# A change to a kernel

A Trainium2 kernel in Tile. Each change is traced through the code before it is run; then its result is given, and at the end why.

## The inputs

From the reference program:

~~~python
D_MODEL = 1024
BATCH = 1
SEQ = 256
DEPTH = 2
D_MIX = D_MODEL
D_FF = 2816
NSA_HEADS = 8
NSA_KV_GROUPS = 2
NSA_HEAD_DIM = 64
NSA_GROUP_SIZE = NSA_HEADS // NSA_KV_GROUPS
NSA_OUT = NSA_HEADS * NSA_HEAD_DIM
NSA_KV_DIM = NSA_KV_GROUPS * NSA_HEAD_DIM
CMP_BLOCK = 32
CMP_STRIDE = 16
SLC_BLOCK = 64
SLC_TOPK = 8
WINDOW = 512
Q_BLOCK = 128
POOL_WINDOWS = (2, 4, 8, 16)
POOL_GROUPS = 4
POOL_GROUP_DIM = 64
POOL_DIM = POOL_GROUPS * POOL_GROUP_DIM
GLA_HEADS = 4
GLA_KEY_DIM = 32
GLA_VAL_DIM = 64
GLA_GATE_RANK = 16
GLA_TAU = 16.0
GLA_CHUNK = 64
GLA_QK = GLA_HEADS * GLA_KEY_DIM
GLA_OUT = GLA_HEADS * GLA_VAL_DIM
IN_SPLITS = (NSA_OUT, NSA_KV_DIM, NSA_KV_DIM, NSA_KV_DIM, NSA_KV_DIM, NSA_KV_DIM, NSA_KV_DIM,
             3 * NSA_HEADS, POOL_DIM, GLA_QK, GLA_QK, GLA_OUT, GLA_GATE_RANK, GLA_OUT)
D_IN = NSA_OUT + 6 * NSA_KV_DIM + 3 * NSA_HEADS + POOL_DIM + 2 * GLA_QK + 2 * GLA_OUT + GLA_GATE_RANK
ALPHA = (2.0 * DEPTH) ** 0.25
LN_EPS = 1e-5
def setup_inputs(seed: int = 0) -> dict:
    key = jax.random.key(seed)
    ks = jax.random.split(key, 16)
    nrm = lambda k, shape, s: jax.random.normal(k, shape, jnp.float32) * s
    L = DEPTH
    return {
        "x": nrm(ks[0], (BATCH, SEQ, D_MODEL), 1.0),
        "ln_g": 1.0 + nrm(ks[1], (L, 3, D_MODEL), 0.05),
        "ln_b": nrm(ks[2], (L, 3, D_MODEL), 0.01),
        "ffn_wg": nrm(ks[3], (L, 2, D_MODEL, D_FF), D_MODEL ** -0.5),
        "ffn_wu": nrm(ks[4], (L, 2, D_MODEL, D_FF), D_MODEL ** -0.5),
        "ffn_wd": nrm(ks[5], (L, 2, D_FF, D_MODEL), BETA * D_FF ** -0.5),
        "w_in": nrm(ks[6], (L, D_MODEL, D_IN), D_MODEL ** -0.5),
        "w_out": nrm(ks[7], (L, D_MIX, D_MODEL), BETA * D_MIX ** -0.5),
        "cmp_pe": nrm(ks[8], (L, 2, CMP_BLOCK, NSA_HEAD_DIM), 0.1),
        "cmp_w1": nrm(ks[9], (L, 2, CMP_BLOCK * NSA_HEAD_DIM, NSA_HEAD_DIM), (CMP_BLOCK * NSA_HEAD_DIM) ** -0.5),
        "cmp_w2": nrm(ks[10], (L, 2, NSA_HEAD_DIM, NSA_HEAD_DIM), NSA_HEAD_DIM ** -0.5),
        "pool_w": nrm(ks[11], (L, POOL_GROUPS, POOL_GROUP_DIM, POOL_GROUP_DIM), POOL_GROUP_DIM ** -0.5),
        "pool_scale": 1.0 + nrm(ks[12], (L, POOL_DIM), 0.1),
        "gla_wa2": nrm(ks[13], (L, GLA_GATE_RANK, GLA_QK), GLA_GATE_RANK ** -0.5),
        "gla_ba": nrm(ks[14], (L, GLA_QK), 0.1),
        "gla_norm_g": 1.0 + nrm(ks[15], (L, GLA_OUT), 0.05),
    }
def setup_inputs(seed=0):
    import zlib
    import numpy as np
    out = dict(_drawn_inputs(seed))
    spreads = {}
    factors = {'cmp_pe': 5.413, 'gla_wa2': 3.987, 'gla_ba': 8.0, 'gla_norm_g': 7.548}
    for name, (base, spread) in spreads.items():
        noise = np.random.default_rng([zlib.crc32(name.encode()), seed]).standard_normal(out[name].shape)
        drawn = base * np.exp(spread * noise) if base else spread * noise
        out[name] = __import__('jax').numpy.asarray(drawn.astype(out[name].dtype))
    for name, factor in factors.items():
        out[name] = (out[name] * factor).astype(out[name].dtype)
    return out
~~~

## The kernel

This version passes the check below.

~~~python
from contextlib import ExitStack
import numpy as np
import concourse.bass as bass
import concourse.tile as tile
from concourse import mybir
import concourse._compat as _compat
def _warn_once_fixed(msg, *args, **kwargs):
    pass
_compat.warn_once_per_call_stack = _warn_once_fixed
_compat.log.warn_once_per_call_stack = _warn_once_fixed
bass.log.warn_once_per_call_stack = _warn_once_fixed
F32 = mybir.dt.float32
F32R = mybir.dt.float32r
BF16 = mybir.dt.bfloat16
U8 = mybir.dt.uint8
AF = mybir.ActivationFunctionType
ALU = mybir.AluOpType
AX = mybir.AxisListType
L = 2
D = 1024
DFF = 2816
NCH = DFF // 256
ALPHA = (2.0 * L) ** 0.25
LN_EPS = 1e-5
RMS_EPS = 1e-6
BIG = 1e30
GELU_C = 0.7978845608028654
POOL_WINDOWS = (2, 4, 8, 16)
W3 = 296
PLAN = ("S2 1 5 T0 6 a4 7 b4 d0 3 d1 2 a5 4 b5 S6 1 5 T2 6 d2 T4 7 d3 3 d4 2 d5 4 "
        "S8 1 5 T6 6 a10 7 d6 3 b10 2 d7 4 T10").split()
LAST = (10, 8, 9)
WARM = ((7, 512), (4, 128))
WIN_ORDER = (3, 0, 1, 2, 4)
ORDER = ("g0 k0 g1 q0 k1 c v0 a0 a0 a0 a0 q1 v1 a0 r1 a0 a1 a1 r0 a1 a1 a1 a1 a1 a1 a1 a1 s "
         "p0 l0 w0 w0 w0 p1 w0 w1 l1 w1 w0 w1 w1 w1")
TAGS = {
    "b2": (("c0", "c1", "qm"), 4),
    "b1": (("zr", "sq", "pl", "c2", "gr", "kv"), 3),
    "b05": (("c3", "az", "mn", "gaT", "qt", "kt", "kq"), 6),
    "P": (("P",), 4),
    "pT": (("pT",), 3),
}
def build(ctx, tc, d):
    nc = tc.nc
    PE, ACT, DVE, POOL = nc.tensor, nc.scalar, nc.vector, nc.gpsimd
    cst = ctx.enter_context(tc.tile_pool(name="cst", bufs=1))
    wp = ctx.enter_context(tc.tile_pool(name="wp", bufs=1))
    act = ctx.enter_context(tc.tile_pool(name="act", bufs=1))
    mix = ctx.enter_context(tc.tile_pool(name="mix", bufs=2))
    psum = ctx.enter_context(tc.tile_pool(name="psum", bufs=2, space=bass.MemoryType.PSUM))
    X = []
    ACT.preload_act_table_set("silu_and_others")
    ident = cst.tile([128, 128], F32, name="ident")
    nc.sync.dma_start(out=ident, in_=d["ident"])
    def load_x(t, h):
        if h == 0:
            X.append(act.tile([128, D], F32, name=f"x{t}"))
        s = slice(h * 512, (h + 1) * 512)
        nc.sync.dma_start(out=X[t][:, s], in_=d["x"][0, t * 128:(t + 1) * 128, s])
    def const(name, shape, dt=F32):
        c = cst.tile(shape, dt, name=name)
        nc.sync.dma_start(out=c, in_=d[name])
        return c
    cau = cst.tile([128, 256], F32, name="cau")
    POOL.memset(cau[:, 0:128], 0.0)
    glam = cst.tile([128, 128], U8, name="glam")
    K = {}
    def late_constants():
        for nm, shape in (("cmask", [128, 2, 16]), ("mask8", [128, 8]), ("hmask", [128, 4]),
                          ("band", [128, 4, 128]), ("bandp", [128, 2, 4, 16])):
            K[nm] = const(nm, shape)
        nc.sync.dma_start(out=cau[:, 128:256], in_=d["cau"])
        tl = mix.tile([128, 128], F32, name="glamf", tag="b2", bufs=4)
        nc.sync.dma_start(out=tl, in_=d["glam"])
        DVE.tensor_copy(out=glam, in_=tl)
    warmed = []
    last_pe = [None]
    def warm_up():
        for n, w in WARM[len(warmed):][:1]:
            warmed.append(bank("acc", 1) if not warmed else warmed[0])
            for i in range(n):
                last_pe[0] = PE.matmul(warmed[0][:, :w], zw[:, 0:128], zw[:, :w], start=True, stop=True)
    zw = mix.tile([128, 512], BF16, name="zw", tag="b2", bufs=4)
    DVE.memset(zw, 0.0)
    ones = cst.tile([128, 64], F32, name="ones")
    POOL.memset(ones, 1.0)
    mhalf = cst.tile([128, 4], F32, name="mhalf")
    POOL.memset(mhalf, -0.5)
    vbd = []
    ats = []
    for t in range(2):
        vbd.append(cst.tile([128, 2, 2, 64], F32, name=f"vbd{t}"))
        a = cst.tile([128, 4, 128], F32, name=f"at{t}")
        POOL.memset(a, 0.0)
        ats.append(a)
    grep = cst.tile([128, 4, 2, 16], F32, name="grep")
    POOL.memset(grep, 0.0)
    units = []
    def halves(src, w):
        units.append(lambda: [split_half(a, w) for a in src])
    def gate_up(l, f, c, q):
        return [d["wgu"][l, f, c, 2 * q + h] for h in range(2)]
    def seven(l, f, c):
        b11, b12, b21, b22 = [], [], [], []
        def load(to, src, pool, name, tags, bufs):
            for a, tag in zip(src, tags):
                to.append(pool.tile([128, 1024], F32, name=name, tag=tag, bufs=bufs))
                last_dma[0] = nc.sync.dma_start(out=to[-1], in_=a)
        def less(a, b, to):
            for x, y, z in zip(a, b, to):
                DVE.tensor_sub(out=z, in0=x, in1=y)
        def parts(ts):
            return [split_tile(x, 1024) for x in ts]
        def f1():
            load(b11, gate_up(l, f, c, 0), mix, "fa", ("qs0", "qs1"), 1)
            return parts(b11)
        def f5():
            load(b12, gate_up(l, f, c + 1, 0), wp, "fb", ("fb0", "fb1"), 1)
            less(b12, b11, b11)
            return parts(b11)
        def f6():
            load(b22, gate_up(l, f, c + 1, 1), mix, "fc", ("pT", "pT"), 3)
            less(b22, b11, b11)
            return parts(b11)
        def f7():
            less(b22, b12, b12)
            return parts(b12)
        def f2():
            load(b21, gate_up(l, f, c, 1), wp, "raw", ("raw", "raw"), 3)
            r = parts(b21)
            less(b21, b11, b11)
            return r
        return {"1": f1, "5": f5, "6": f6, "7": f7, "2": f2, "3": lambda: parts(b22), "4": lambda: parts(b11)}
    for l in range(L):
        def ffn_units(f):
            def down(c):
                if c >= 0:
                    halves([d["wd"][l, f, (2 * c + h) * 128:(2 * c + h + 1) * 128, :] for h in range(2)], 1024)
            for c in range(2):
                for q in range(2):
                    halves(gate_up(l, f, c, q), 1024)
            for x in PLAN:
                if x[0] == "S":
                    fs = seven(l, f, int(x[1:]))
                elif x[0] in "ab":
                    halves(gate_up(l, f, int(x[1:]), "ab".index(x[0])), 1024)
                elif x[0] == "d":
                    down(int(x[1:]))
                elif x[0] != "T":
                    units.append(fs[x])
            for c in LAST:
                down(c)
        ffn_units(0)
        for c in WIN_ORDER:
            for q in range(2):
                if c == 3:
                    halves([d["win3"][l, 2 * q + h] for h in range(2)], 2 * W3)
                else:
                    halves([d["win"][l, min(c, 3), 2 * q + h] for h in range(2)], 1024)
        for q in range(4):
            halves([d["wout"][l, (2 * q + h) * 128:(2 * q + h + 1) * 128, :] for h in range(2)], 1024)
        ffn_units(1)
    made = []
    last_dma = [None]
    x1_after = []
    def split_tiles():
        return (wp.tile([128, 1024], F32R, name="wh", bufs=8), wp.tile([128, 1024], F32R, name="wl", bufs=8))
    def split_tile(raw, w):
        wh, wl = split_tiles()
        ACT.activation(out=wh[:, :w], in_=raw[:, :w], func=AF.Copy)
        DVE.tensor_sub(out=wl[:, :w], in0=raw[:, :w], in1=wh[:, :w].bitcast(F32))
        return wh, wl
    def split_half(src, w, parts=1, between=None):
        raw = wp.tile([128, 1024], F32, name="raw", bufs=3)
        wh, wl = split_tiles()
        for i in range(parts):
            s = slice(i * w // parts, (i + 1) * w // parts)
            last_dma[0] = nc.sync.dma_start(out=raw[:, s], in_=src[:, s])
            if between:
                between[i]()
            ACT.activation(out=wh[:, s], in_=raw[:, s], func=AF.Copy)
            DVE.tensor_sub(out=wl[:, s], in0=raw[:, s], in1=wh[:, s].bitcast(F32))
        return wh, wl
    def split_weights(n):
        while len(made) < min(n, len(units)):
            made.append(units[len(made)]())
    pos = [0, 0]
    ahead = [1]
    def unit(t):
        u = pos[t]
        pos[t] += 1
        split_weights(u + 1 + ahead[0])
        return made[u]
    def both():
        u = unit(0)
        assert unit(1) is u
        return u
    pinned = [False]
    def pe(ins):
        if pinned[0]:
            tc.keep_in_program_order(ins)
        last_pe[0] = ins
    def mm3(ps, xh, xl, wh, wl, start, stop):
        pe(PE.matmul(ps, xh, wh, start=start, stop=False))
        pe(PE.matmul(ps, xh, wl, start=False, stop=False))
        pe(PE.matmul(ps, xl, wh, start=False, stop=stop))
    def split(hi, lo, src):
        ACT.activation(out=hi, in_=src, func=AF.Copy)
        DVE.tensor_sub(out=lo, in0=src, in1=hi.bitcast(F32))
    class Bank:
        def __init__(self):
            self.first = None
        def mm(self, out, lhsT, rhs):
            if self.first is None:
                self.first = PE.matmul(out, lhsT, rhs, start=True, stop=False, skip_group_check=True)
            else:
                with tc.issue_after(self.first.ins):
                    PE.matmul(out, lhsT, rhs, start=False, stop=True, skip_group_check=True)
    def bank(kind, t):
        return psum.tile([128, 512], F32, name=f"{kind}{t}", bufs=2 if kind == "acc" else 1)
    def transposes(t, srcs, kind="tr"):
        p = bank(kind, t)
        for i, s in enumerate(srcs):
            last_pe[0] = PE.transpose(p[:, i * 128:(i + 1) * 128], s, ident)
        return p
    XT = [None, None]
    def make_xT(t, qs=(0, 1), sums=None):
        if 0 in qs:
            XT[t] = (act.tile([128, 8, 128], F32R, name=f"xh{t}"), act.tile([128, 8, 128], F32R, name=f"xl{t}"))
        xh, xl = XT[t]
        for q in qs:
            p = transposes(t, [X[t][:, (4 * q + i) * 128:(4 * q + i + 1) * 128] for i in range(4)], ("tr", "acc")[q])
            split(xh[:, 4 * q:4 * q + 4, :], xl[:, 4 * q:4 * q + 4, :], p.rearrange("p (a b) -> p a b", a=4))
            if sums is not None:
                if (t, q) != (1, 1):
                    f = sums[t, q] = mix.tile([128, 512], F32, name=f"a{t}{q}", tag=("c40", "c41", "at011")[2 * t + q], bufs=1)
                    ACT.activation(out=f, in_=p, func=AF.Copy)
                else:
                    f = sums["s"] = mix.tile([128, 512], F32, name="s1", tag="vblk", bufs=1)
                    DVE.tensor_add(out=f, in0=p, in1=sums[1, 0])
    def make_sums(sums):
        s1, a11, a12, a21 = sums["s"], sums[0, 0], sums[0, 1], sums[1, 0]
        big = cst.tile([128, 2, 2, 4, 128], F32R, name="sb", tag="s_w1")
        def parts(f, i):
            tl = cst.tile([128, 2, 4, 128], F32R, name=f"sa{i}", tag=("ksh", "ksl")[i]) if i < 2 else big[:, i - 2]
            split(tl[:, 0], tl[:, 1], f.rearrange("p (a b) -> p a b", a=4))
            return tl[:, 0], tl[:, 1]
        yield parts(s1, 0)
        DVE.tensor_sub(out=s1, in0=s1, in1=a11)
        yield parts(s1, 1)
        DVE.tensor_sub(out=a21, in0=a11, in1=a21)
        yield parts(a21, 2)
        DVE.tensor_sub(out=a12, in0=a12, in1=s1)
        yield parts(a12, 3)
    lnp = {}
    def ln_params(l, i):
        if (l, i) not in lnp:
            r = []
            for nm in ("ln_g", "ln_b"):
                tl = act.tile([128, D], F32, name="lnp_" + nm)
                src = d[nm][l, i]
                src = bass.AP(tensor=src.tensor, offset=src.offset, ap=[[0, 128], [1, D]])
                (nc.gpsimd if l + i else nc.sync).dma_start(out=tl, in_=src)
                r.append(tl)
            lnp[l, i] = r
        return lnp[l, i]
    def layer_norm(t, accs, l, i):
        g, b = ln_params(l, i)
        x = X[t]
        st = mix.tile([128, 2, 6], F32, name=f"st{t}", bufs=1)
        for h in range(2):
            s = slice(h * 512, (h + 1) * 512)
            DVE.scalar_tensor_tensor(out=x[:, s], in0=x[:, s], scalar=ALPHA, in1=accs[h], op0=ALU.mult, op1=ALU.add)
            DVE.bn_stats(out=st[:, h, :], in_=x[:, s])
        mv = mix.tile([128, 2], F32, name=f"mv{t}", bufs=1)
        DVE.bn_aggr(out=mv, in_=st)
        ve = mix.tile([128, 2], F32, name=f"ve{t}", bufs=1)
        DVE.tensor_scalar(out=ve[:, 0:1], in0=mv[:, 1:2], scalar1=LN_EPS, scalar2=None, op0=ALU.add)
        POOL.tensor_tensor(out=ve[:, 1:2], in0=ve[:, 0:1], in1=mhalf[:, 0:1], op=ALU.pow)
        for h in range(2):
            s = slice(h * 512, (h + 1) * 512)
            DVE.scalar_tensor_tensor(out=x[:, s], in0=x[:, s], scalar=mv[:, 0:1], in1=g[:, s], op0=ALU.subtract,
                                     op1=ALU.mult)
            DVE.scalar_tensor_tensor(out=x[:, s], in0=x[:, s], scalar=ve[:, 1:2], in1=b[:, s], op0=ALU.mult,
                                     op1=ALU.add)
            if (l, i) == (L - 1, 2):
                nc.sync.dma_start(out=d["out"][0, t * 128:(t + 1) * 128, s], in_=x[:, s])
    class Ffn:
        def __init__(self, l, i, sums):
            self.l, self.i, self.sums = l, i, sums
            self.ps, self.hh, self.h = {}, {}, {}
            self.accs = [[], []]
            self.cc = 0
            self.free = [("g", 0), ("g", 1), ("tr", 0), ("tr", 1)]
        def bank(self):
            which = self.free.pop(0)
            return which, bank(*which)
        def glu(self, t, c, q):
            xh, xl = XT[t]
            if q == 0:
                self.ps[t] = self.bank() if c else (None, bank("acc", t))
            which, ps = self.ps[t]
            u = unit(t)
            for h in range(2):
                wh, wl = u[h]
                for kk in range(2):
                    k = 4 * q + 2 * h + kk
                    s = slice(kk * 512, kk * 512 + 512)
                    mm3(ps, xh[:, k, :], xl[:, k, :], wh[:, s], wl[:, s], k == 0, k == 7)
                    x1_after.append(last_pe[0])
            if q == 0:
                return
            if c % 2 == 0:
                hh = cst.tile([128, 2, 256], F32, name=f"hh{t}", tag=("zA", "zB")[t])
                self.hh[t, c // 2] = [hh[:, 0], hh[:, 1]]
            with tc.high_priority():
                sg = act.tile([128, 256], F32, name="sg", bufs=2)
                ACT.activation(out=sg, in_=ps[:, 0:256], func=AF.Silu)
                DVE.scalar_tensor_tensor(out=self.hh[t, c // 2][c % 2], in0=sg, scalar=0.5, in1=ps[:, 256:512],
                                         op0=ALU.mult, op1=ALU.mult)
            if which:
                self.free.append(which)
        def product(self, ps, x, first=True):
            xh, xl = x
            u = both()
            for h in range(2):
                wh, wl = u[h]
                for kk in range(2):
                    k = 2 * h + kk
                    s = slice(kk * 512, kk * 512 + 512)
                    for n, (a, w) in enumerate(((xh, wh), (xh, wl), (xl, wh))):
                        pe(PE.matmul(ps, a[:, k, :], w[:, s], start=first and k == 0 and n == 0, stop=k == 3 and n == 2,
                                     skip_group_check=True))
        def plan(self):
            a = [[tuple(p[:, 4 * q:4 * q + 4] for p in XT[t]) for q in range(2)] for t in range(2)]
            left = {"1": a[0][0], "2": a[0][1], "4": a[1][1]}
            sums = make_sums(self.sums)
            left["5"] = next(sums)
            def f32():
                self.cc += 1
                return mix.tile([128, 512], F32, name="cc", tag=("cc", "c40", "c41", "at011", "vblk")[self.cc % 5], bufs=1)
            def copy(b):
                r = f32()
                ACT.activation(out=r, in_=b, func=AF.Copy)
                return r
            for x in PLAN:
                if x[0] == "S":
                    c = int(x[1:])
                    (w1, b1), (w5, b5) = self.bank(), self.bank()
                    if not m0 and c == 8:
                        with tc.issue_after(last_dma[0].ins):
                            late_constants()
                            m0.append(Mix(0))
                            ln_params(0, 0)
                elif x[0] in "abTd":
                    for t in range(2):
                        if x[0] == "T":
                            self.h_T(t, int(x[1:]) // 2)
                        elif x[0] == "d":
                            self.down(t, int(x[1:]))
                        else:
                            self.glu(t, int(x[1:]), "ab".index(x[0]))
                    continue
                else:
                    if x in "673" and x not in left:
                        left[x] = next(sums)
                    self.product(b1 if x in "1674" else b5, left[x], x in "152")
                with tc.high_priority():
                    if x == "1":
                        c11 = copy(b1)
                    elif x == "6":
                        u = copy(b1)
                    elif x == "7":
                        c22 = copy(b1)
                        DVE.tensor_add(out=c22, in0=b5, in1=c22)
                        self.gated(1, c + 1, c22)
                    elif x == "3":
                        DVE.tensor_add(out=u, in0=b5, in1=u)
                        self.gated(0, c + 1, u)
                    elif x == "2":
                        DVE.tensor_add(out=c11, in0=b5, in1=c11)
                        self.gated(0, c, c11)
                        self.free.append(w5)
                    elif x == "4":
                        self.gated(1, c, b1, f32())
                        self.free.append(w1)
        def gated(self, t, c, x, to=None):
            if to is None:
                to = x
            ACT.activation(out=to[:, 0:256], in_=x[:, 0:256], func=AF.Silu)
            DVE.scalar_tensor_tensor(out=to[:, 0:256], in0=to[:, 0:256], scalar=0.5, in1=x[:, 256:512], op0=ALU.mult,
                                     op1=ALU.mult)
            self.hh.setdefault((t, c // 2), [None, None])[c % 2] = to
        def h_T(self, t, g):
            src = self.hh.pop((t, g))
            if 2 * g == NCH - 1:
                src = src[:1]
            n = 2 * len(src)
            which, p = self.bank()
            for i, x in enumerate(x[:, j * 128:(j + 1) * 128] for x in src for j in range(2)):
                pe(PE.transpose(p[:, i * 128:(i + 1) * 128], x, ident))
            with tc.high_priority():
                hi = mix.tile([128, 4, 128], F32R, name="hi", tag="P", bufs=4)
                lo = mix.tile([128, 4, 128], F32R, name="lo", tag="b2", bufs=4)
                split(hi[:, 0:n], lo[:, 0:n], p[:, 0:128 * n].rearrange("p (a b) -> p a b", a=n))
            self.h[t, g] = (hi, lo)
            self.free.append(which)
        def down(self, t, c):
            accs = self.accs[t]
            if c == 0:
                accs.extend([bank("acc", t), bank("acc", t)])
            u = unit(t)
            hi, lo = self.h[t, c // 2]
            order = [(kk, h) for kk in range(2) for h in range(2)]
            if c == LAST[-1]:
                order.sort(key=lambda o: o[1])
            for kk, h in order:
                wh, wl = u[kk]
                s = slice(h * 512, h * 512 + 512)
                k = 2 * (c % 2) + kk
                mm3(accs[h], hi[:, k, :], lo[:, k, :], wh[:, s], wl[:, s],
                    c == 0 and kk == 0, c == LAST[-1] and kk == 1)
        def middle(self):
            ahead[0] = 3
            pinned[0] = True
            self.plan()
            ahead[0] = 1
            pinned[0] = False
        def end(self, t, sums):
            self.h_T(t, 4)
            for c in LAST:
                self.down(t, c)
            layer_norm(t, self.accs[t], self.l, self.i)
            if (self.l, self.i) != (L - 1, 2):
                make_xT(t, sums=sums)
    def layer_small(l):
        s = {}
        q = nc.gpsimd if l else nc.sync
        def ld(nm, shape, src):
            tl = cst.tile(shape, F32, name="s_" + nm)
            q.dma_start(out=tl, in_=src)
            s[nm] = tl
        ld("wa2", [128, 128], d["wa2"][l])
        ld("cols", [128, 3], d["cols"][l])
        ng = d["gla_norm_g"][l]
        ld("ng", [128, 256], bass.AP(tensor=ng.tensor, offset=ng.offset, ap=[[0, 128], [1, 256]]))
        ld("pe", [128, 2, 8, 4], d["pe"][l])
        ld("w1", [128, 16, 128], d["w1"][l])
        ld("w2k", [128, 128], d["w2k"][l])
        ld("w2v", [128, 64], d["w2v"][l])
        ld("pw", [128, 2, 128], d["pw"][l])
        return s
    class Mix:
        def __init__(self, l):
            self.l = l
            self.sm = layer_small(l)
            self.t = [dict(), dict()]
            self.sums = {}
            self.zA = cst.tile([128, 8, 16, 4], F32, name="zA")
            self.zB = cst.tile([128, 8, 16, 4], F32, name="zB")
            self.ksh = cst.tile([128, 2, 2, 256], F32R, name="ksh")
            self.ksl = cst.tile([128, 2, 2, 256], F32R, name="ksl")
    def mt(t, name, shape, dt=F32):
        for tag, (names, n) in TAGS.items():
            if name in names:
                return mix.tile(shape, dt, name=f"{name}{t}", tag=tag, bufs=n)
        return mix.tile(shape, dt, name=f"{name}{t}", bufs=1)
    def win_mm(m, t, n, kind):
        xh, xl = XT[t]
        ps = bank(kind, t)
        for q in range(2):
            u = unit(t)
            for h in range(2):
                wh, wl = u[h]
                for kk in range(2):
                    k = 4 * q + 2 * h + kk
                    s = slice(kk * n, kk * n + n)
                    mm3(ps[:, :n], xh[:, k, :], xl[:, k, :], wh[:, s], wl[:, s], k == 0, k == 7)
        return ps
    def chunk_gates(m, t):
        v, sm = m.t[t], m.sm
        ps = win_mm(m, t, W3, "g")
        grs = v["grs"] = mt(t, "grs", [128, 256])
        c3 = mt(t, "c3", [128, 128])
        ACT.activation(out=c3, in_=ps[:, 168:296], func=AF.Copy)
        if t == 0:
            silu = ACT.activation(out=grs, in_=ps[:, 0:256], func=AF.Silu)
            with tc.issue_after(silu.ins):
                m.table = ACT.preload_act_table_set("natural_log_exp_and_others")
        else:
            gr = mt(t, "gr", [128, 256])
            ACT.activation(out=gr, in_=ps[:, 0:256], func=AF.Copy)
        eg = v["eg"] = mt(t, "eg", [128, 3, 4, 2])
        egf = eg.rearrange("p a b c -> p (a b c)")
        with tc.issue_after(m.table.ins):
            ACT.activation(out=egf, in_=c3[:, 104:128], func=AF.Exp, scale=-1.0)
        DVE.tensor_scalar(out=egf, in0=egf, scalar1=1.0, scalar2=None, op0=ALU.add)
        if t == 1:
            ACT.activation(out=grs, in_=gr, func=AF.Exp, scale=-1.0)
            DVE.tensor_scalar(out=grs, in0=grs, scalar1=1.0, scalar2=None, op0=ALU.add)
            DVE.reciprocal(out=grs, in_=grs)
            POOL.tensor_mul(out=grs, in0=grs, in1=gr)
        POOL.tensor_mul(out=grs, in0=grs, in1=sm["ng"])
        p = transposes(t, [c3])
        gaT = mt(t, "gaT", [128, 128])
        DVE.tensor_copy(out=gaT, in_=p[:, 0:128])
        zp = bank("tr", t)
        PE.matmul(zp[:, 0:128], sm["wa2"], gaT, start=True, stop=True)
        az = mt(t, "az", [128, 128])
        mn = mt(t, "mn", [128, 128])
        ba = sm["cols"][:, 0:1]
        ACT.activation(out=az, in_=zp[:, 0:128], func=AF.Abs, bias=ba)
        DVE.tensor_scalar(out=mn, in0=zp[:, 0:128], scalar1=ba, scalar2=0.0, op0=ALU.add, op1=ALU.min)
        ACT.activation(out=az, in_=az, func=AF.Exp, scale=-1.0)
        ACT.activation(out=az, in_=az, func=AF.Ln, bias=1.0)
        DVE.tensor_sub(out=mn, in0=mn, in1=az)
        bc = mt(t, "bc", [128, 128])
        for c in range(2):
            s = slice(c * 64, c * 64 + 64)
            DVE.tensor_tensor_scan(out=bc[:, s], data0=ones, data1=mn[:, s], initial=0.0, op0=ALU.mult, op1=ALU.add)
        bl = mt(t, "bl", [128, 2])
        DVE.tensor_scalar(out=bl, in0=bc[:, 63:128:64], scalar1=1.0 / 16, scalar2=None, op0=ALU.mult)
        eb = v["eb"] = mt(t, "eb", [128, 128])
        enb = v["enb"] = mt(t, "enb", [128, 128])
        ekh = v["ekh"] = mt(t, "ekh", [128, 128])
        ACT.activation(out=eb, in_=bc, func=AF.Exp, scale=1.0 / 16)
        ACT.activation(out=enb, in_=bc, func=AF.Exp, scale=-1.0 / 16)
        for c in range(2):
            s = slice(c * 64, c * 64 + 64)
            ACT.activation(out=ekh[:, s], in_=bc[:, s], func=AF.Exp, scale=-1.0 / 16, bias=bl[:, c:c + 1])
    def chunk_keys(m, t):
        sm = m.sm
        ps = win_mm(m, t, 512, "acc")
        c0 = mt(t, "c0", [128, 4, 2, 64])
        ACT.activation(out=c0, in_=ps[:, 0:256].rearrange("p (a d) -> p a d", a=4)[:, :, None, :].to_broadcast([128, 4, 2, 64]),
                       func=AF.Copy)
        kv = mt(t, "kv", [128, 256])
        ACT.activation(out=kv, in_=ps[:, 256:512], func=AF.Copy)
        p = transposes(t, [c0[:, i].rearrange("p a d -> p (a d)") for i in range(4)])
        pk = p.rearrange("p (b g c) -> p g b c", b=2, g=2)
        ts = slice(t * 128, (t + 1) * 128)
        split(m.ksh[:, :, :, ts], m.ksl[:, :, :, ts], pk)
        p2 = transposes(t, [kv[:, 0:128], kv[:, 128:256]])[:, 0:256].rearrange("p (a b) -> p a b", a=2)
        zr = mt(t, "zr", [128, 8, 8, 4])
        zr5 = zr.rearrange("p a i (k g) -> p a i k g", k=2)
        for g in range(2):
            for par in range(2):
                src = p2[g * 64:(g + 1) * 64].rearrange("p k (i a r) -> p k i a r", a=8, r=2)[:, :, :, :, par]
                dst = zr5[par * 64:(par + 1) * 64, :, :, :, g].rearrange("p a i k -> p k i a")
                DVE.tensor_copy(out=dst, in_=src)
        for ab, z in ((0, m.zA), (1, m.zB)):
            DVE.tensor_tensor(out=z[:, :, t * 8:t * 8 + 8, :], in0=zr,
                              in1=sm["pe"][:, ab, :, None, :].to_broadcast([128, 8, 8, 4]), op=ALU.add)
    def compress(m):
        sm = m.sm
        hp = bank("tr", 1)
        for ab, z in ((0, m.zA), (1, m.zB)):
            for pp in range(8):
                PE.matmul(hp[:, 0:60], sm["w1"][:, ab * 8 + pp, :], z[:, pp, ab:ab + 15, :].rearrange("p a b -> p (a b)"),
                          start=(ab == 0 and pp == 0), stop=(ab == 1 and pp == 7))
        xg = mt("", "xg", [128, 2, 15])
        for kv in range(2):
            DVE.tensor_copy(out=xg[kv * 64:(kv + 1) * 64],
                            in_=hp[kv * 64:(kv + 1) * 64, 0:60].rearrange("p (i k g) -> p k g i", k=2, g=2)[:, kv])
        gs = mt("", "tg", [128, 2, 15])
        DVE.tensor_mul(out=gs, in0=xg, in1=xg)
        DVE.scalar_tensor_tensor(out=gs, in0=gs, scalar=0.044715, in1=xg, op0=ALU.mult, op1=ALU.mult)
        DVE.scalar_tensor_tensor(out=gs, in0=gs, scalar=-30.0, in1=xg, op0=ALU.max, op1=ALU.add)
        ACT.activation(out=gs, in_=gs, func=AF.Exp, scale=-2.0 * GELU_C)
        DVE.tensor_scalar(out=gs, in0=gs, scalar1=1.0, scalar2=None, op0=ALU.add)
        DVE.reciprocal(out=gs, in_=gs)
        DVE.tensor_mul(out=gs, in0=gs, in1=xg)
        DVE.tensor_copy(out=grep[:, :, :, 0:15], in_=gs[:, None, :, :].to_broadcast([128, 4, 2, 15]))
        kp = bank("tr", 1)
        gflat = grep.rearrange("p a b c -> p (a b c)")
        PE.matmul(kp[:, 0:128], sm["w2k"], gflat, start=True, stop=True)
        kcb = m.kcb = mt("", "kcb", [128, 2, 2, 16], F32R)
        split(kcb[:, :, 0], kcb[:, :, 1], kp[:, 0:32].rearrange("p (a b) -> p a b", a=2))
        vp = bank("tr", 1)
        PE.matmul(vp[:, 0:64], gflat, sm["w2v"], start=True, stop=True)
        vblk = m.vblk = mt("", "vblk", [128, 8, 64])
        DVE.tensor_tensor(out=vblk, in0=vp[:, None, 0:64].to_broadcast([128, 8, 64]),
                          in1=K["mask8"][:, :, None].to_broadcast([128, 8, 64]), op=ALU.mult)
    def chunk_values(m, t):
        v, l = m.t[t], m.l
        eb, enb, ekh = v["eb"], v["enb"], v["ekh"]
        ps = win_mm(m, t, 512, "acc")
        ACT.activation(out=vbd[t], in_=ps[:, 0:256].rearrange("p (b g c) -> p b g c", b=2, g=2), func=AF.Copy)
        c2 = mt(t, "c2", [128, 256])
        DVE.tensor_copy(out=c2, in_=ps[:, 256:512])
        p = transposes(t, [c2[:, 0:128], c2[:, 128:256]])
        gqT, gkT = p[:, 0:128], p[:, 128:256]
        qt = mt(t, "qt", [128, 128])
        kt = mt(t, "kt", [128, 128])
        DVE.tensor_mul(out=qt, in0=gqT, in1=eb)
        DVE.tensor_mul(out=kt, in0=gkT, in1=enb)
        kq = mt(t, "kq", [128, 128])
        DVE.tensor_mul(out=kq[:, 0:64], in0=gkT[:, 0:64], in1=ekh[:, 0:64])
        DVE.tensor_copy(out=kq[:, 64:128], in_=kt[:, 64:128])
        qm = mt(t, "qm", [128, 2, 4, 64])
        DVE.tensor_tensor(out=qm, in0=qt.rearrange("p (c q) -> p c q", c=2)[:, :, None, :].to_broadcast([128, 2, 4, 64]),
                          in1=K["hmask"][:, None, :, None].to_broadcast([128, 2, 4, 64]), op=ALU.mult)
        qm2 = qm.rearrange("p c h q -> p c (h q)")
        a1 = bank("tr", t)
        bk = Bank()
        bk.mm(a1[:, 0:256], kt, qm2[:, 0, :])
        bk.mm(a1[:, 256:512], kq, qm2[:, 1, :])
        at = ats[t]
        for c in range(2):
            s = slice(c * 64, c * 64 + 64)
            DVE.copy_predicated(out=at[:, :, s], mask=glam[:, None, s].to_broadcast([128, 4, 64]),
                                data=a1[:, c * 256:(c + 1) * 256].rearrange("p (a b) -> p a b", a=4))
        if t == 0:
            kh0 = m.kh0 = mt(t, "kh0", [128, 128])
            DVE.tensor_scalar(out=kh0[:, 0:64], in0=kq[:, 0:64], scalar1=eb[:, 127:128], scalar2=None, op0=ALU.mult)
            DVE.tensor_mul(out=kh0[:, 64:128], in0=gkT[:, 64:128], in1=ekh[:, 64:128])
        else:
            kh0 = m.kh0
            kh1 = mt(t, "kh1", [128, 128])
            DVE.tensor_scalar(out=kh1, in0=kh0, scalar1=eb[:, 63:64], scalar2=None, op0=ALU.mult)
            a3 = bank("tr", t)
            PE.matmul(a3[:, 0:256], kh0, qm2[:, 0, :], start=True, stop=True)
            PE.matmul(a3[:, 256:512], kh1, qm2[:, 1, :], start=True, stop=True)
            at01 = v["at01"] = mt(t, "at01", [128, 4, 128])
            for c in range(2):
                ACT.activation(out=at01[:, :, c * 64:(c + 1) * 64],
                               in_=a3[:, c * 256:(c + 1) * 256].rearrange("p (a b) -> p a b", a=4), func=AF.Copy)
    def chunk_queries(m, t):
        v = m.t[t]
        ps = win_mm(m, t, 512, "g")
        qs = v["qs"] = mt(t, "qs", [128, 8, 128], F32R)
        ps8 = ps.rearrange("p (a d) -> p a d", a=8)
        for q in range(2):
            c1 = mt(t, "c1", [128, 4, 2, 64])
            ACT.activation(out=c1, in_=ps8[:, 4 * q:4 * q + 4, None, :].to_broadcast([128, 4, 2, 64]), func=AF.Copy)
            p = transposes(t, [c1[:, i].rearrange("p a d -> p (a d)") for i in range(4)])
            p4 = p.rearrange("p (a b) -> p a b", a=4)
            o = qs[:, 4 * q:4 * q + 4, :]
            ACT.activation(out=o, in_=p4, func=AF.Copy, scale=-0.125)
            DVE.scalar_tensor_tensor(out=o[64:128], in0=p4[64:128], scalar=-0.125, in1=o[64:128].bitcast(F32), op0=ALU.mult,
                                     op1=ALU.subtract)
    def chunk_rest(m, t):
        v = m.t[t]
        ps = win_mm(m, t, 512, "g")
        c4 = v["c4"] = mt(t, "c4", [128, 512])
        ACT.activation(out=c4, in_=ps, func=AF.Copy)
    def cat_tiles(m, t):
        v = m.t[t]
        if "cat" not in v:
            v["cat"] = (act.tile([128, 8, 128], F32R, name=f"ch{t}", tag=f"xh{t}"),
                        act.tile([128, 8, 128], F32R, name=f"cl{t}", tag=f"xl{t}"))
        return v["cat"]
    def attention(m, t):
        v = m.t[t]
        qs, eg = v["qs"], v["eg"]
        cf = mt(t, "cf", [128, 4, 2, 2])
        sums = mt(t, "sums", [128, 4, 2, 2])
        mx = mt(t, "mx", [128, 4, 2, 2])
        if t == 0:
            items = [(j, (0, 1)) for j in range(4)]
            nk = 128
        else:
            items = [(j, (g,)) for j in range(4) for g in range(2)]
            nk = 256
        ng = 512 // nk
        P = {}
        def softmax(i):
            j, gs = items[i]
            gsl = slice(gs[0], gs[-1] + 1)
            sc = bank(("acc", "g")[i % 2], t)
            sc3 = sc.rearrange("p (a b) -> p a b", a=ng)
            bk = Bank()
            for n, g in enumerate(gs):
                for kk in (m.ksh, m.ksl):
                    bk.mm(sc3[:, 2 * n:2 * n + 2, :], qs[:, 2 * j + g, :], kk[:, g, :, 0:nk])
            pj = P[i] = mt(t, "P", [128, ng, nk])
            cfv = cf[:, j, gsl, :].rearrange("p a b -> p (a b)")
            for k in range(ng):
                g, br = gs[k // 2], k % 2
                DVE.tensor_tensor_reduce(out=pj[:, k, :], in0=sc3[:, k, :], in1=cau[:, 256 - nk:256], scale=1.0,
                                         scalar=BIG, op0=ALU.add, op1=ALU.min, accum_out=mx[:, j, g, br:br + 1])
                m.last_exp = ACT.activation(out=pj[:, k, :], in_=pj[:, k, :], func=AF.Exp, scale=-1.0,
                                            bias=mx[:, j, g, br:br + 1], accum_out=sums[:, j, g, br:br + 1])
            DVE.tensor_mul(out=cf[:, j, gsl], in0=sums[:, j, gsl], in1=eg[:, 1:3, j, gsl].rearrange("p b g -> p g b"))
            DVE.reciprocal(out=cfv, in_=cfv)
            DVE.tensor_tensor(out=pj, in0=pj, in1=cfv[:, :, None].to_broadcast([128, ng, nk]), op=ALU.mult)
        C = {}
        def cmp_softmax():
            kcb = m.kcb
            sc = bank("tr", t)
            bk = Bank()
            for h in range(8):
                bk.mm(sc[:, h * 32:(h + 1) * 32], qs[:, h, :], kcb[:, h % 2].rearrange("p a b -> p (a b)"))
            sc4 = sc[:, 0:256].rearrange("p (a k b) -> p a k b", a=8, k=2)
            pc = C["pc"] = mt(t, "pc", [128, 8, 16])
            m8 = mt(t, "m8", [128, 8])
            DVE.tensor_tensor(out=pc, in0=sc4[:, :, 0, :], in1=K["cmask"][:, t, None, :].to_broadcast([128, 8, 16]),
                              op=ALU.add)
            DVE.tensor_tensor(out=pc, in0=pc, in1=sc4[:, :, 1, :], op=ALU.add)
            DVE.tensor_reduce(out=m8, in_=pc, axis=AX.X, op=ALU.min)
            DVE.tensor_scalar(out=m8, in0=m8, scalar1=BIG / 10, scalar2=None, op0=ALU.min)
            DVE.tensor_tensor(out=pc, in0=pc, in1=m8[:, :, None].to_broadcast([128, 8, 16]), op=ALU.subtract)
            ACT.activation(out=pc, in_=pc, func=AF.Exp, scale=-1.0)
            DVE.tensor_reduce(out=m8, in_=pc, axis=AX.X, op=ALU.add)
            DVE.tensor_scalar(out=m8, in0=m8, scalar1=0.5, scalar2=None, op0=ALU.max)
            DVE.tensor_mul(out=m8, in0=m8, in1=eg[:, 0].rearrange("p a b -> p (a b)"))
            DVE.reciprocal(out=m8, in_=m8)
            DVE.tensor_tensor(out=pc, in0=pc, in1=m8[:, :, None].to_broadcast([128, 8, 16]), op=ALU.mult)
        def cmp_transpose():
            p = transposes(t, [C["pc"].rearrange("p a b -> p (a b)")])
            pcT = C["pcT"] = mt(t, "pcT", [128, 128])
            DVE.tensor_copy(out=pcT, in_=p[:, 0:128])
        bks = [Bank(), Bank()]
        op = []
        PT = {}
        def transpose_p(i):
            pj = P.pop(i).rearrange("p a b -> p (a b)")
            p = transposes(t, [pj[:, k * 128:(k + 1) * 128] for k in range(4)])
            j, gs = items[i]
            if j % 2 == 0:
                PT[j // 2, gs[0]] = mt(t, "pT", [128, 4, 2, 128])
            ACT.activation(out=PT[j // 2, gs[0]][:, :, j % 2, :], in_=p.rearrange("p (a b) -> p a b", a=4), func=AF.Copy)
        def values(i):
            j, gs = items[i]
            if j % 2 == 0 or gs[-1] == 0:
                return
            if not op:
                op.append(bank("acc", t))
            jj = j // 2
            pts = (PT[jj, 0], PT.pop((jj, 0))) if t == 0 else (PT.pop((jj, 0)), PT.pop((jj, 1)))
            for br in range(2):
                for k in range(t + 1):
                    for g in range(2):
                        n = (g * 2 + br) if t == 0 else (br * 2 + k)
                        bks[g].mm(op[0][g * 64:(g + 1) * 64, jj * 256:(jj + 1) * 256], vbd[k][:, br, g, :],
                                  pts[g][:, n].rearrange("p a b -> p (a b)"))
        n = len(items)
        softmax(0)
        softmax(1)
        cmp_softmax()
        yield
        transpose_p(0)
        for i in range(n):
            if i + 2 < n:
                softmax(i + 2)
            if i + 1 < n:
                transpose_p(i + 1)
            if i == 1:
                cmp_transpose()
            values(i)
            yield
        for j in range(4):
            with tc.issue_after(bks[0].first.ins):
                bks[1].mm(op[0][:, j * 128:(j + 1) * 128], m.vblk[:, 2 * j:2 * j + 2, :].rearrange("p a b -> p (a b)"),
                          C["pcT"])
        cth, ctl = cat_tiles(m, t)
        split(cth[:, 0:4, :], ctl[:, 0:4, :], op[0].rearrange("p (a b) -> p a b", a=4))
        yield
    def gla_out(m, t):
        v = m.t[t]
        at, c4 = ats[t], v["c4"]
        cth, ctl = cat_tiles(m, t)
        ob = bank("tr", t)
        if t == 0:
            for h in range(4):
                PE.matmul(ob[:, h * 64:(h + 1) * 64], at[:, h, :], c4[:, h * 64:(h + 1) * 64], start=True, stop=True)
        else:
            c40 = m.t[0]["c4"]
            bk = Bank()
            for h in range(4):
                s = slice(h * 64, (h + 1) * 64)
                bk.mm(ob[:, s], v["at01"][:, h, :], c40[:, s])
                bk.mm(ob[:, s], at[:, h, :], c4[:, s])
        ob4 = ob[:, 0:256].rearrange("p (a b) -> p a b", a=4)
        sq = mt(t, "sq", [128, 4, 64])
        ACT.activation(out=sq, in_=ob4, func=AF.Square)
        ms = mt(t, "ms", [128, 8])
        DVE.tensor_reduce(out=ms[:, 0:4], in_=sq, axis=AX.X, op=ALU.add)
        DVE.tensor_scalar(out=ms[:, 0:4], in0=ms[:, 0:4], scalar1=1.0 / 64, scalar2=RMS_EPS, op0=ALU.mult, op1=ALU.add)
        POOL.tensor_tensor(out=ms[:, 4:8], in0=ms[:, 0:4], in1=mhalf, op=ALU.pow)
        DVE.tensor_tensor(out=sq, in0=ob4, in1=ms[:, 4:8, None].to_broadcast([128, 4, 64]), op=ALU.mult)
        sqf = sq.rearrange("p a b -> p (a b)")
        DVE.tensor_mul(out=sqf, in0=sqf, in1=v["grs"])
        p = transposes(t, [sqf[:, 0:128], sqf[:, 128:256]])
        split(cth[:, 6:8, :], ctl[:, 6:8, :], p[:, 0:256].rearrange("p (a b) -> p a b", a=2))
    def pooling(m, t):
        v, sm = m.t[t], m.sm
        c4 = v["c4"]
        cth, ctl = cat_tiles(m, t)
        pb = bank("tr", t)
        bks = [Bank(), Bank()]
        for pr in range(2):
            for s in range(2):
                g = 2 * pr + s
                us = slice(256 + g * 64, 256 + (g + 1) * 64)
                o = pb[s * 64:(s + 1) * 64, pr * 128:(pr + 1) * 128]
                bks[s].mm(o, c4[:, us], K["band"][:, g, :])
            for s in range(2):
                g = 2 * pr + s
                us = slice(256 + g * 64, 256 + (g + 1) * 64)
                o = pb[s * 64:(s + 1) * 64, pr * 128:pr * 128 + 16]
                bks[s].mm(o, m.t[0]["c4"][:, us], K["bandp"][:, t, g, :])
        pl = mt(t, "pl", [128, 2, 128])
        DVE.tensor_copy(out=pl, in_=pb[:, 0:256].rearrange("p (a b) -> p a b", a=2))
        yp = bank("tr", t)
        for pr in range(2):
            PE.matmul(yp[:, pr * 128:(pr + 1) * 128], sm["pw"][:, pr, :], pl[:, pr, :], start=True, stop=True)
        for pr in range(2):
            sc_ = sm["cols"][:, 1 + pr:2 + pr]
            s = yp[:, pr * 128:(pr + 1) * 128]
            ACT.activation(out=cth[:, 4 + pr, :], in_=s, func=AF.Copy, scale=sc_)
            DVE.scalar_tensor_tensor(out=ctl[:, 4 + pr, :], in0=s, scalar=sc_, in1=cth[:, 4 + pr, :].bitcast(F32),
                                     op0=ALU.mult, op1=ALU.subtract)
    def wout(m, t):
        cth, ctl = cat_tiles(m, t)
        accs = [bank("acc", t), bank("acc", t)]
        for q in range(4):
            u = unit(t)
            order = [(kk, h) for kk in range(2) for h in range(2)]
            if q == 3:
                order.sort(key=lambda o: o[1])
            for kk, h in order:
                k = 2 * q + kk
                wh, wl = u[kk]
                s = slice(h * 512, h * 512 + 512)
                mm3(accs[h], cth[:, k, :], ctl[:, k, :], wh[:, s], wl[:, s], k == 0, k == 7)
            yield
        layer_norm(t, accs, m.l, 1)
        make_xT(t, sums=m.sums)
    def run(g, n=None):
        k = 0
        while n is None or k < n:
            if next(g, "end") == "end":
                return
            k += 1
    def ffn(l, i, sums, after):
        f = Ffn(l, i, sums)
        if (l, i) == (0, 0):
            warm_up()
            load_x(0, 0)
            make_xT(0, (0,), sums)
            with tc.issue_after(last_pe[0].ins):
                warm_up()
            first = split_half(gate_up(0, 0, 0, 0)[0], 1024, 2, (lambda: load_x(0, 1), lambda: load_x(1, 0)))
            with tc.issue_after(last_pe[0].ins):
                make_xT(0, (1,), sums)
            load_x(1, 1)
            made.append([first, split_half(gate_up(0, 0, 0, 0)[1], 1024)])
            f.glu(0, 0, 0)
            with tc.issue_after(x1_after[0].ins):
                make_xT(1, sums=sums)
            f.glu(1, 0, 0)
            f.glu(0, 0, 1)
            f.glu(1, 0, 1)
            f.glu(0, 1, 0)
        else:
            f.glu(0, 0, 0)
            f.glu(0, 0, 1)
            f.glu(0, 1, 0)
            f.glu(1, 0, 0)
            f.glu(1, 0, 1)
        f.glu(0, 1, 1)
        f.glu(1, 1, 0)
        f.glu(1, 1, 1)
        f.middle()
        for t in range(2):
            f.end(t, after)
    m0 = []
    sums = {}
    for l in range(L):
        ffn(l, 0, sums, None)
        m = m0[0] if l == 0 else Mix(l)
        att = [attention(m, t) for t in range(2)]
        out = [wout(m, t) for t in range(2)]
        for op in ORDER.split():
            t = int(op[1]) if len(op) > 1 else 0
            if op == "c":
                compress(m)
            elif op == "s":
                with tc.issue_after(m.last_exp.ins):
                    ACT.preload_act_table_set("silu_and_others")
            elif op[0] == "a":
                run(att[t], 1)
            elif op[0] == "w":
                run(out[t], 1)
            else:
                {"g": chunk_gates, "k": chunk_keys, "q": chunk_queries, "v": chunk_values, "r": chunk_rest, "p": pooling,
                 "l": gla_out}[op[0]](m, t)
        for g in att + out:
            assert next(g, "end") == "end"
        nxt = {}
        ffn(l, 2, m.sums, nxt)
        sums = nxt
def _layout(inp):
    f = {k: np.asarray(v) for k, v in inp.items()}
    a = {}
    c = np.ascontiguousarray
    for k in ("x", "ln_g", "ln_b", "gla_norm_g"):
        a[k] = c(f[k])
    a["wd"] = c(f["ffn_wd"])
    wg = f["ffn_wg"].reshape(L, 2, 4, 2, 128, NCH, 256)
    wu = f["ffn_wu"].reshape(L, 2, 4, 2, 128, NCH, 256)
    gu = np.stack([wg, wu], axis=6)
    a["wgu"] = c(gu.transpose(0, 1, 5, 2, 4, 3, 6, 7).reshape(L, 2, NCH, 4, 128, 1024))
    q = [h * 64 + np.arange(64) for j in range(4) for h in (j, 4 + j)]
    r = np.arange
    gl = np.array([1280 + (g * 4 + j) * 3 + br for br in range(3) for j in range(4) for g in range(2)])
    chunks = [
        np.concatenate([r(768, 896), r(1024, 1152), r(512, 640), r(640, 768)]),
        np.concatenate(q),
        np.concatenate([r(896, 1024), r(1152, 1280), r(1560, 1688), r(1688, 1816)]),
        np.concatenate([r(1816, 2072), r(1304, 1560)]),
    ]
    wi = f["w_in"].reshape(L, 4, 2, 128, 2344)
    a["win"] = c(np.stack([wi[..., ch] for ch in chunks], axis=1).transpose(0, 1, 2, 4, 3, 5).reshape(L, 4, 4, 128, 1024))
    c3 = np.concatenate([r(2088, 2344), r(2072, 2088), gl])
    a["win3"] = c(wi[..., c3].transpose(0, 1, 3, 2, 4).reshape(L, 4, 128, 2 * W3))
    rows = np.concatenate(q + [r(512, 768), r(768, 1024)])
    a["wout"] = c(f["w_out"][:, rows, :])
    pe = f["cmp_pe"].reshape(L, 2, 2, 8, 2, 64)
    pe = pe.transpose(0, 4, 5, 2, 3, 1).reshape(L, 128, 2, 8, 2)
    a["pe"] = c(np.repeat(pe, 2, axis=4))
    w1 = f["cmp_w1"].reshape(L, 2, 16, 128, 64)
    a["w1"] = c(w1.transpose(0, 3, 2, 1, 4).reshape(L, 128, 16, 128))
    w2 = f["cmp_w2"]
    dt = w2.dtype
    a["w2k"] = np.zeros((L, 128, 128), dt)
    a["w2k"][:, :64, :64] = w2[:, 0]
    a["w2k"][:, :64, 64:] = w2[:, 0]
    a["w2v"] = np.zeros((L, 128, 64), dt)
    a["w2v"][:, 64:] = w2[:, 1]
    a["pw"] = np.zeros((L, 128, 2, 128), dt)
    for g in range(4):
        s = (g % 2) * 64
        a["pw"][:, s:s + 64, g // 2, s:s + 64] = f["pool_w"][:, g]
    a["wa2"] = np.zeros((L, 128, 128), dt)
    a["wa2"][:, 88:104] = f["gla_wa2"]
    a["cols"] = c(np.concatenate([f["gla_ba"][:, :, None], f["pool_scale"].reshape(L, 2, 128).transpose(0, 2, 1)], axis=2))
    f4 = np.float32
    i, j = np.arange(128)[:, None], np.arange(128)[None, :]
    a["ident"] = np.eye(128, dtype=f4)
    a["cau"] = np.where(j <= i, 0, BIG).astype(f4)
    n = np.arange(16)[None, None, :]
    tt = np.arange(2)[None, :, None] * 128 + i[:, :, None]
    a["cmask"] = np.where((n < 15) & (n * 16 + 31 <= tt), 0, BIG).astype(f4)
    a["mask8"] = (np.arange(8)[None, :] == i // 16).astype(f4)
    a["hmask"] = np.where(np.arange(4)[None, :] == i // 32, 32.0 ** -0.5, 0).astype(f4)
    a["glam"] = (i <= j).astype(f4)
    band = np.zeros((128, 4, 128), f4)
    bandp = np.zeros((128, 2, 4, 16), f4)
    for g, w in enumerate(POOL_WINDOWS):
        win = (i <= j) & (i > j - w)
        band[:, g] = np.where(win, f4(1) / f4(w), 0) - (i == j)
        bandp[:, 0, g] = np.where(win & (j < w), f4(1) / (j + 1).astype(f4) - f4(1) / f4(w), 0)[:, :16]
        bandp[:, 1, g] = np.where(i - 128 > j - w, f4(1) / f4(w), 0)[:, :16]
    a["band"], a["bandp"] = band, bandp
    return {k: c(v) for k, v in a.items()}
def kernel(**inputs):
    import concourse.bacc as bacc
    from concourse.bass_utils import run_bass_kernel_spmd
    nc = bacc.Bacc("TRN2", target_bir_lowering=False, num_devices=1, dynamic_dma_scratch_size=8192)
    arrays, d = {}, {}
    for name, a in _layout(inputs).items():
        arrays["in_" + name] = a
        d[name] = nc.dram_tensor("in_" + name, a.shape, mybir.dt.from_np(a.dtype), kind="ExternalInput").ap()
    d["out"] = nc.dram_tensor("out_0_dram", (1, 256, D), F32, kind="ExternalOutput").ap()
    with tile.TileContext(nc) as tc:
        with ExitStack() as ctx:
            build(ctx, tc, d)
    r = run_bass_kernel_spmd(nc, [arrays], core_ids=[0])
    return r.results[0]["out_0_dram"]
~~~

## The check

Each version is built for the chip and then run in the instruction-level simulator with its race detector on. The run must end, and the outputs must be finite and agree with the reference within bounds. A version can fail by a data race, a semaphore race, a deadlock, NaN or inf, wrong values, a read of memory that it has not written, or a refusal by the build. The simulator fills memory that was never written with NaN and refuses most reads of bytes that still belong to an earlier tile. Tile gives a tile its slot at its first write; tiles of one tag take their slots in the order in which the code first writes them, while other ready work may be reordered; a deadlock over slots is found when the kernel is built. The race detector takes semaphore waits and drains, with what follows from them, as order. Queue order serves between TensorE's matmuls and transposes, except in the row-tile case below; on another engine it does not order a compute instruction's write after an earlier compute instruction's read, whatever the distance. It also counts as data races, when nothing orders them, two engines on one PSUM bank and 32-partition quadrant, reads included; two matmuls from different row tiles of one tiling mode into one bank and quadrant; and two Pool instructions in which different Q7 cores both read or both write the same 16 partitions, the cores being counted from each operand's start partition. A wait on an engine's compute instruction covers its earlier compute instructions. Most reads of SBUF or PSUM bytes last written under another tensor's name are refused, padding included.

## Change 1, to the kernel above

~~~diff
--- before.py
+++ after.py
@@ -27,8 +27,8 @@
 GELU_C = 0.7978845608028654
 POOL_WINDOWS = (2, 4, 8, 16)
 W3 = 296
-PLAN = ("S2 1 5 T0 6 a4 7 b4 d0 3 d1 2 a5 4 b5 S6 1 5 T2 6 d2 T4 7 d3 3 d4 2 d5 4 "
-        "S8 1 5 T6 6 a10 7 d6 3 b10 2 d7 4 T10").split()
+PLAN = ("a2 T0 b2 S4 1 5 a3 6 b3 7 T2 d0 3 d1 2 4 S6 1 5 T4 6 d2 7 d3 3 a10 2 b10 4 "
+        "S8 1 5 T6 6 d4 7 d5 T10 3 d6 2 d7 4").split()
 LAST = (10, 8, 9)
 WARM = ((7, 512), (4, 128))
 WIN_ORDER = (3, 0, 1, 2, 4)
@@ -246,12 +246,13 @@
             tl = cst.tile([128, 2, 4, 128], F32R, name=f"sa{i}", tag=("ksh", "ksl")[i]) if i < 2 else big[:, i - 2]
             split(tl[:, 0], tl[:, 1], f.rearrange("p (a b) -> p a b", a=4))
             return tl[:, 0], tl[:, 1]
-        yield parts(s1, 0)
+        first = parts(s1, 0)
         DVE.tensor_sub(out=s1, in0=s1, in1=a11)
+        DVE.tensor_sub(out=a21, in0=a11, in1=a21)
+        DVE.tensor_sub(out=a12, in0=a12, in1=s1)
+        yield first
         yield parts(s1, 1)
-        DVE.tensor_sub(out=a21, in0=a11, in1=a21)
         yield parts(a21, 2)
-        DVE.tensor_sub(out=a12, in0=a12, in1=s1)
         yield parts(a12, 3)
     lnp = {}
     def ln_params(l, i):
@@ -336,10 +337,9 @@
             a = [[tuple(p[:, 4 * q:4 * q + 4] for p in XT[t]) for q in range(2)] for t in range(2)]
             left = {"1": a[0][0], "2": a[0][1], "4": a[1][1]}
             sums = make_sums(self.sums)
-            left["5"] = next(sums)
             def f32():
                 self.cc += 1
-                return mix.tile([128, 512], F32, name="cc", tag=("cc", "c40", "c41", "at011", "vblk")[self.cc % 5], bufs=1)
+                return mix.tile([128, 512], F32, name="cc", tag=("vblk", "cc", "c40", "at011", "c41")[self.cc % 5], bufs=1)
             def copy(b):
                 r = f32()
                 ACT.activation(out=r, in_=b, func=AF.Copy)
@@ -363,7 +363,7 @@
                             self.glu(t, int(x[1:]), "ab".index(x[0]))
                     continue
                 else:
-                    if x in "673" and x not in left:
+                    if x in "5673" and x not in left:
                         left[x] = next(sums)
                     self.product(b1 if x in "1674" else b5, left[x], x in "152")
                 with tc.high_priority():
~~~

### Trace

1. The hunks.
- `PLAN`: new order; the S groups are now 4, 6, 8 and the plain chunks `a2 b2 a3 b3 a10 b10`. This touches the weight unit order, the `free` banks (g0, g1, tr0, tr1), `hh` (tags zA/zB), `hi`/`lo` (tags P, b2; bufs 4).
- `make_sums`: the three subtractions move before the first yield. Their tags: a11=c40, a12=c41, a21=at011, s1=vblk; the parts go to ksh, ksl, s_w1.
- `plan`: `left["5"]` is now made lazily at the first "5". The `cc` tag cycle becomes vblk, cc, c40, at011, c41.

2. Coverage. Chunks 0, 1 come from `ffn`, 2, 3, 10 are plain, and 4 to 9 come from S4, S6, S8. The downs d0 to d7 plus `LAST` cover 0 to 10 once. `h_T` uses `int(x[1:]) // 2`: T0, T2, T4, T6, T10 give g = 0, 1, 2, 3, 5, and `end` gives 4. T2 follows b3, T4 follows S4's "4", T6 follows S6's "4", T10 follows b10. Each d follows its T. Units and `plan` read the same `PLAN`, so they stay aligned.

3. Values in `make_sums`. `first = parts(s1, 0)` reads s1 before `s1 -= a11`. Then a21 = a11 − a21 and a12 = a12 − (new s1), the same values as before. `next` is called in the order 5, 6, 7, 3 in S4, so each yield reaches the same key.

4. The `cc` tags with bufs=1. `self.cc` is incremented first, so calls 1 to 4 take cc, c40, at011, c41. In S4:
- "1": `c11` on cc, which is free.
- "6": `u` on c40; a11's last read came at "5".
- "7": `c22` on at011; `parts(a21, 2)` is traced just before.
- "4": c41; a12 was split at "3".

In S6, calls 5 to 8 take vblk, cc, c40, at011.
- vblk at "1": s1 was last read at S4's "6".
- cc at "6": the old c11 is hh(0, chunk 4), consumed by T4, which now sits before "6".
- c40 and at011 hold hh(0,5) and hh(1,5), also consumed by T4.

In S8, calls 9 to 12 take c41, vblk, cc, c40.
- c41 held hh(1,4), consumed by T4.
- vblk held hh(0,6), consumed by T6, before "6".
- cc at "7" held hh(0,7), consumed by T6.
- c40 at "4" held hh(1,7), consumed by T6.

Every previous holder's readers precede the new write in trace order.

5. `hh` on zA/zB, one slot each. `hh` for g=0 is written at chunk 0. `a2` has q=0 and returns at `if q == 0: return`. T0 reads, and only then b2 writes the new `hh`. T2 reads it before b10 writes again. `Mix(0)` is created at S8 in FFN (0,0), after b10, but `m.zA` is first written in `chunk_keys`, long after T10. In the passing code the order of tile calls differed (zA before the b10 tile); slots go by first write, so neither order blocks.

6. PSUM banks, `free` = [g0, g1, tr0, tr1] in some order after chunk 1.
- a2 takes 2. T0 takes and returns one at a time. b2 returns 2.
- S4 takes 2, a3 takes 2 (list empty), "6" needs none, b3 returns 2, T2 has 2. "2" and "4" return both.
- S6: T4 has 2 free, a10 takes 2, "2" returns w5, b10 returns 2, "4" returns w1.
- S8: T6 and T10 have 2 free.

`pop(0)` never meets an empty list.

7. Tag P (4 slots) for `hi`. T0 takes 2 and T2 takes 2. T4 needs g=0 released: d0, d1 come before it. T6 needs g=1: d2, d3 come before it. T10 needs g=2: d4, d5 precede it. `end` g=4 needs g=3: d6, d7 precede it. On tag b2, `glamf` at S8 arrives with g=1 released and g=2 live; T6 makes 3 live once glamf is copied, and T10 follows d5. Four slots suffice.

8. Weight lookahead: `ahead` = 3, `wh`/`wl` have 8 slots, two per unit, so units u to u+3 fill them exactly. For `glu`, `unit(0)` at u traces the split of u+3, reusing the slots of u−1, whose readers for both t are already traced. The `fc` tiles on pT (3 slots): S6's f6 loads two tiles while S4's b22 is last read at "3", five units earlier. `fa` b11 is last split at S4's "4", directly before S6's f1 load, so the load waits on an earlier-traced read. `raw` holds b21 only inside f2.

9. Late split into ksh and s_w1. `sa0` is now written at S4's "5", `big` at "7". In FFN (0,0), `layer_small` loads `s_w1` at S8. That DMA on the sync queue needs `big` released, and `big` is last read by S8's "3" product. At S8's start units through S8's "6" minus one are made (1, 5 and earlier; lookahead 3 from S6's "4" covers 1, 5, 6). Later weight DMAs (d4, d5) may be needed before "3". The slot is given at first write, and other ready work may be reordered, so the scheduler issues those DMAs while w1 waits. No cycle follows: "3" depends on no `Mix` load. The `glam` copy waits only on a b2 slot.

10. Forecast. Values, banks and slots close. The riskiest new access is the `u` write on tag cc at S6's "6", closed by T4 standing before it in `PLAN`; the same holds for vblk and T6. A slot deadlock at build is the remaining risk, but no cycle was found. The version is expected to pass.

Verdict before the run: it passes the check (chance of passing: 82 in 100).

### Result

The version deadlocked.

~~~text
DeadlockException: Deadlock detected!
Tile lnp_ln_g_5962 (needed by I-5963, InstDMACopy from kernel.py::265) is waiting for a slot of tag 'lnp_ln_g' (without tag= or offset=, a tile's tag is its name) of pool 'act' (bufs=1); all of that tag's slots are held by lnp_ln_g_4414.
Tile lnp_ln_b_5964 (needed by I-5965, InstDMACopy from kernel.py::265) is waiting for a slot of tag 'lnp_ln_b' (without tag= or offset=, a tile's tag is its name) of pool 'act' (bufs=1); all of that tag's slots are held by lnp_ln_b_4416.
Tile fb_5135 (needed by I-5136, InstDMACopy from kernel.py::109) is waiting for a slot of tag 'fb0' of pool 'wp' (bufs=1); all of that tag's slots are held by fb_4718.
Tile fb_5137 (needed by I-5138, InstDMACopy from kernel.py::109) is waiting for a slot of tag 'fb1' of pool 'wp' (bufs=1); all of that tag's slots are held by fb_4720.
Tile fc_5166 (needed by I-5167, InstDMACopy from kernel.py::109) is waiting for a slot of tag 'pT' of pool 'mix' (bufs=3); all of that tag's slots are held by fc_4821, fc_4823, fc_5164.
Tile fa_5099 (needed by I-5100, InstDMACopy from kernel.py::109) is waiting for a slot of tag 'qs0' of pool 'mix' (bufs=1); all of that tag's slots are held by fa_4706.
Tile fa_5101 (needed by I-5102, InstDMACopy from kernel.py::109) is waiting for a slot of tag 'qs1' of pool 'mix' (bufs=1); all of that tag's slots are held by fa_4708.
Tile wh_4557 (needed by I-4560, InstActivation from kernel.py::182) is waiting for a slot of tag 'wh' (without tag= or offset=, a tile's tag is its name) of pool 'wp' (bufs=8); all of that tag's slots are held by wh_4295, wh_4301, wh_4331, wh_4337, wh_4391, wh_4397, wh_4533, wh_4539.
Tile tr0_4452 (needed by I-4453, InstMatmult from kernel.py::402) is waiting for a slot of tag 'tr0' (without tag= or offset=, a tile's tag is its name) of pool 'psum' (bufs=1); all of that tag's slots are held by tr0_4434.
[cut]
~~~

## Trying a fix

The decisive line is tr0: tr0_4452, for the transpose of h_T, waits on tr0_4434. The numbers match end of FFN (0,2): end(0) calls layer_norm (likely lnp_ln_g_4414) and make_xT, whose bank is tr0_4434. Its reader a00 needs tag c40. That slot holds hh(1,8), call 12 of f32, read only by h_T(1,4) in end(1). The new PLAN leaves free as g0, tr0, g1, tr1, so h_T(0,4) takes g0 and h_T(1,4) takes tr0, closing a cycle; the old PLAN gave g0. The lnp, fa, fb, fc and wh lines are likely followers; the message is cut. A repair must put h_T(1,4) ahead of make_xT(0). Tracing both h_T calls in end(0) does this for any rotation of free, unlike another tag cycle.

~~~diff
--- before.py
+++ after.py
@@ -429,5 +429,7 @@
             pinned[0] = False
         def end(self, t, sums):
-            self.h_T(t, 4)
+            if t == 0:
+                for o in range(2):
+                    self.h_T(o, 4)
             for c in LAST:
                 self.down(t, c)
~~~

tr0 is now first written by h_T(1,4), whose reads also release c40, before make_xT(0) asks for either. Tags P and b2 hold the pairs of g=5 and g=4, four tiles each, because d6 and d7 have released g=3. Both hh pairs are written before end. The remaining risk is a second cycle in layer 1 or a late race that the build failure hid; neither shows in the slot counts. Chance of passing: 88 in 100.

The patched version passed the check.

The run confirms that the patched version builds and passes; it was not run on a chip. No printed line names c40: the message is cut, and that half of the cycle is read from the code. The printed numbers agree with it. From tr0_4434 to tr0_4452 there is room for exactly the transposes, splits, the second bank tile `acc0` and two sum tiles with their copies of `make_xT(0)` with sums. The patch cures the cycle and keeps the whole change, but P and b2 now hold both pairs through the downs of `end(0)`. Two phrases overreach: "read only by h_T(1,4)", since `gated` also reads that tile as `in0=to[:, 0:256]`, and "must put", since a rotation that gave `h_T(1, 4)` a g bank would also break it, as would a tag cycle that kept hh(1,8) and hh(1,9) off c40 and c41.

## Why change 1 failed

A `bufs=1` tag is free only after all readers of its holder. Two slots therefore close a cycle when a reader that would free the bank must first get a slot of the tag, while a reader that would free the tag must first get the bank.

`ffn(l, 2, m.sums, nxt)` for l=0 is the one FFN call whose `end` runs `make_xT` with sums. The original kernel also left an unread tile on c40 there, hh(1,9). Its `free` ended as [g1, g0, tr0, tr1], so `make_xT(0)` kept no bank that `h_T(1, 4)` needed.

On a chip. The build stops while the instructions are being ordered, so no program exists and nothing reaches a chip.

The trace in hindsight. Step 7 visited `end` only for its P slots; no step checked c40 or tr0 there.

Step 4 placed S8's "4" on c40 correctly, then closed with "Every previous holder's readers precede the new write in trace order." That covered only writes inside `plan`. The next user of c40 is `tag=("c40", "c41", "at011")[2 * t + q]` in `make_xT`, and it was traced in `end(0)`, before `h_T(1, 4)`.

Step 6 wrote "in some order" and counted banks without naming them. It assumed that a non-empty list suffices, while `make_xT` takes tr0 through `transposes`, outside `free`. Running the pops by name shows the clash.

Step 10's "no cycle was found" rested on both gaps. The patched version mends the order of `end` and leaves the rotation as the change made it.

Three smaller errors do not bear on the result. In step 7, T6 makes four tiles live on tag b2 (two of g=2 and two of g=3), not three; four slots still suffice. In step 8, S4's "3" lies six units before S6's "6", not five. In step 9, the lookahead includes S8's "6", so "minus one" is wrong.

To carry over. When a change reorders a schedule that pops banks from a rotating list or cycles `bufs=1` tags, run the rotation by name past the end of the loop. Check each last holder against later code that takes the same tag or bank outside the list.
